# A change to a kernel

A Trainium2 kernel in raw Bass. Each change is traced through the code before it is run; then its result is given, and at the end why.

## The inputs

From the reference program:

~~~python
D_MODEL = 1024
BATCH = 1
SEQ = 128
DEPTH = 1
DEC_BATCH = 1
DEC_SEQ = 512
PAST_LEN = 128
GRID_W = 64
D_RNN = 1024
RNN_HEADS = 16
RNN_HB = D_RNN // RNN_HEADS
CONV_W = 4
RG_C = 8.0
D_POOL = 512
POOL_WINDOWS = (2, 4, 8, 16)
POOL_GROUPS = 4
POOL_GW = D_POOL // POOL_GROUPS
D_IN = 2 * D_RNN + D_POOL + 2 * D_MODEL
PEER_HEADS = 8
PEER_DKEY = 256
PEER_DHALF = PEER_DKEY // 2
N_KEYS = 128
N_EXPERTS = N_KEYS * N_KEYS
PEER_TOPK = 16
PEER_BLOCK = 128
EPS = 1e-6
POS_BASE = 10000.0
kernel_name = 'hybrid_rglru_pool_peer_flow_step'
_drawn_inputs = setup_inputs
def setup_inputs(seed: int = 0) -> dict:
    key = jax.random.key(seed)
    ks = jax.random.split(key, 32)
    f32 = jnp.float32
    def nrm(k, shape, scale):
        return jax.random.normal(k, shape, f32) * scale
    a8 = jax.random.uniform(ks[14], (DEPTH, 2, D_RNN), f32, 0.9, 0.999)
    sig = a8 ** (1.0 / RG_C)
    rg_lambda = jnp.log(sig) - jnp.log1p(-sig)
    return {
        'x_prompt': nrm(ks[0], (BATCH, SEQ, D_MODEL), 1.0),
        'x_sample': nrm(ks[1], (DEC_BATCH, DEC_SEQ, D_MODEL), 1.0),
        'state_rglru': nrm(ks[2], (DEC_BATCH, DEPTH, 2, D_RNN), 0.5),
        'c': nrm(ks[3], (DEC_BATCH, D_MODEL), 1.0),
        'c_ctx': nrm(ks[4], (D_MODEL,), 1.0),
        'norm1_g': 1.0 + nrm(ks[5], (DEPTH, D_MODEL), 0.02),
        'norm2_g': 1.0 + nrm(ks[6], (DEPTH, D_MODEL), 0.02),
        'w_mod': nrm(ks[7], (DEPTH, D_MODEL, 6 * D_MODEL), D_MODEL ** -0.5),
        'b_mod': nrm(ks[8], (DEPTH, 6 * D_MODEL), 0.01),
        'w_in': nrm(ks[9], (DEPTH, D_MODEL, D_IN), D_MODEL ** -0.5),
        'conv_w': nrm(ks[10], (DEPTH, CONV_W, D_RNN), CONV_W ** -0.5),
        'conv_b': nrm(ks[11], (DEPTH, D_RNN), 0.01),
        'rg_wa': nrm(ks[12], (DEPTH, 2, RNN_HEADS, RNN_HB, RNN_HB), RNN_HB ** -0.5),
        'rg_ba': nrm(ks[13], (DEPTH, 2, D_RNN), 0.01),
        'rg_wx': nrm(ks[15], (DEPTH, 2, RNN_HEADS, RNN_HB, RNN_HB), RNN_HB ** -0.5),
        'rg_bx': nrm(ks[16], (DEPTH, 2, D_RNN), 0.01),
        'rg_lambda': rg_lambda,
        'w_up_rnn': nrm(ks[17], (DEPTH, D_RNN, D_MODEL), D_RNN ** -0.5),
        'pool_w': nrm(ks[18], (DEPTH, POOL_GROUPS, POOL_GW, POOL_GW), POOL_GW ** -0.5),
        'pool_b': nrm(ks[19], (DEPTH, D_POOL), 0.01),
        'pool_scale': 1.0 + nrm(ks[20], (DEPTH, D_POOL), 0.02),
        'w_up_pool': nrm(ks[21], (DEPTH, D_POOL, D_MODEL), D_POOL ** -0.5),
        'w_o': nrm(ks[22], (DEPTH, D_MODEL, D_MODEL), D_MODEL ** -0.5),
        'peer_wq': nrm(ks[23], (DEPTH, D_MODEL, PEER_HEADS * PEER_DKEY), D_MODEL ** -0.5),
        'peer_keys': nrm(ks[24], (DEPTH, PEER_HEADS, 2, N_KEYS, PEER_DHALF), PEER_DHALF ** -0.5),
        'peer_u': nrm(ks[25], (DEPTH, N_EXPERTS, D_MODEL), D_MODEL ** -0.5),
        'peer_v': nrm(ks[26], (DEPTH, N_EXPERTS, D_MODEL), 1.0),
        'final_g': 1.0 + nrm(ks[27], (D_MODEL,), 0.02),
    }
def setup_inputs(seed=0):
    import zlib
    import numpy as np
    out = dict(_drawn_inputs(seed))
    spreads = {}
    factors = {'rg_ba': 32.162,
     'rg_bx': 16.334,
     'pool_b': 4.361,
     'pool_scale': 3.482,
     'final_g': 29.426,
     'conv_b': 2.73}
    for name, (base, spread) in spreads.items():
        noise = np.random.default_rng([zlib.crc32(name.encode()), seed]).standard_normal(out[name].shape)
        drawn = base * np.exp(spread * noise) if base else spread * noise
        out[name] = __import__('jax').numpy.asarray(drawn.astype(out[name].dtype))
    for name, factor in factors.items():
        out[name] = (out[name] * factor).astype(out[name].dtype)
    return out
~~~

## The kernel

This version passes the check below. Parts that the changes do not touch are left out, as marked.

~~~python
import concourse.bass as bass
from concourse import mybir
D = 1024
KC = D // 128
TA, TB = 128, 512
T = TA + TB
HALF = T // 2
NT = T // 128
HEADS, TOPK, NKEY = 8, 16, 128
SLOTS = HEADS * TOPK
EPS = 1e-6
RAW, SPL, SBANKS = 4, 2, 2
GAP = 3
W = TA + GAP + TB + 1
WH = W // 2
PADX = 16
PW = PADX + TA + PADX + TB + PADX
BIG = -3.0e38
UR = 4
V_N1, V_N2, V_BMOD, V_CW, V_CB, V_BA, V_BX, V_LAM, V_PB, V_PS, V_FG, V_ST, V_END = (
    0, 8, 16, 64, 96, 104, 120, 136, 152, 156, 160, 168, 184)
NB = 112
NE = 128
B_U, B_V = NB, NB + NE
def products():
    out = [("xp", 0), ("yr", 0), ("xp", 1), ("yr", 1), ("xp", 2), ("gb", 0), ("xp", 3), ("gb", 1), ("xr", 0), ("xr", 1)]
    for m in range(KC):
        out += beside(m)
    out += [("ga", m) for m in range(2, 6)]
    for m in range(KC):
        out.append(("upr", m))
        if m + 6 < KC:
            out.append(("ga", m + 6))
    return out + [("wo", m) for m in range(KC)] + [("wq", m) for m in range(16)]
def beside(m):
    if m == 0:
        return [("xr", 2), ("ga", 0), ("ga", 1), ("upp", 0)]
    if m < 6:
        return [("xr", m + 2), ("yr", m + 1), ("gb", m + 1), ("upp", m)]
    return [("yr", 7), ("gb", 7)] if m == 6 else [("upp", 6), ("upp", 7)]
def after(name, m):
    if name == "ga":
        return [14 + m] if m >= 2 else []
    if name == "upr":
        return [22 + m]
    if name == "wo":
        return [30 + 2 * m, 31 + 2 * m] if m < 2 else [32 + m]
    return []
def stream():
    out = [("mod", m) for m in range(RAW)]
    for name, m in products():
        out.append((name, m))
        out += [("mod", n) for n in after(name, m)]
        if (name, m) == ("wq", 1):
            out += [("mod", 40 + n) for n in range(8)]
    return out
G = {p: n for n, p in enumerate(products())}
POS = {p: n for n, p in enumerate(stream())}
def dram_block(name, m):
    if name == "mod":
        return m if m < 16 else 36 + 8 * ((m - 16) // 4) + 2 * ((m - 16) % 4) + 1
    base, step = {"xp": (16, 1), "xr": (20, 1), "yr": (28, 1), "ga": (36, 8), "upr": (38, 8), "gb": (40, 8),
                  "upp": (42, 8), "wo": (100, 1), "wq": (108, 1)}[name]
    return base + step * m
P_U = len(G)
P_V = P_U + NE
N_PAIR = P_U // 2
MODC = 416
def MODB(m):
    return 0 if 30 <= m < 40 else 1
S_H1, S_PB, S_A, S_MG, S_H2, S_END = 0, 8, 12, 20, 28, 36
def hold(eng, sem, value, settled):
    eng.wait_ge(sem, value)
    eng.sem_inc(settled, 1)
class Chain:
    def __init__(self, eng, sem, settled):
        self.eng, self.sem, self.settled, self.total, self.base, self.n, self.looping = eng, sem, settled, 0, 0, 0, False
    def enter(self, i, per):
        if not self.looping:
            self.total, self.looping = self.total + self.n, True
        self.base, self.n, self.per = i * per + self.total, 0, per
    def leave(self, times):
        assert self.n == self.per, (self.n, self.per)
        self.total += times * self.per
        self.base, self.n, self.looping = self.total, 0, False
    def link(self, ins):
        ins.then_inc(self.sem, 1)
        self.n += 1
    def wait(self):
        if isinstance(self.base, int):
            self.eng.wait_ge(self.sem, self.base + self.n)
        else:
            hold(self.eng, self.sem, self.base + self.n, self.settled)
    def step(self, ins):
        self.link(ins)
        self.wait()
def build(nc, xT, posT, cT, vecs_d, iota_d, invc_d, gw_d, pw_d, keys_d, wblk, ublk, u_tab, v_tab, ident_d, iota128_d, gel_d, gate_d, yT, st_out):
    f32, f32r, u32 = mybir.dt.float32, mybir.dt.float32r, mybir.dt.uint32
    ALU, ACT, AX = mybir.AluOpType, mybir.ActivationFunctionType, mybir.AxisListType
    ds = bass.ds
    keep = []
    def sb(name, shape, dt=f32):
        g = nc.sbuf_tensor(name, shape, dt)
        t = g.__enter__()
        keep.append(g)
        return t
    def free_to(mark):
        while len(keep) > mark:
            keep.pop().__exit__(None, None, None)
    def sem(name):
        return nc.semaphore(name).__enter__()
    x = sb("x", [128, KC, T])
    free_to(0)
    pbHi = sb("pbHi", [128, 4, T], f32r)
    pbLo = sb("pbLo", [128, 4, T], f32r)
    raw = sb("raw", [128, RAW, D])
    wHi = sb("wHi", [128, SPL, D], f32r)
    wLo = sb("wLo", [128, SPL, D], f32r)
    vecs = sb("vecs", [128, V_END])
    ident = sb("ident", [128, 128])
    iota128 = sb("iota128", [128, 128])
    ones = sb("ones", [128, 128])
    iota16 = sb("iota16", [128, 16])
    cvec = sb("cvec", [128, KC * 2])
    csig = sb("csig", [128, KC * 2])
    mod = sb("mod", [128, 48, 2])
    scl1 = sb("scl1", [128, KC, 2])
    scl2 = sb("scl2", [128, KC, 2])
# ... lines 129 to 172 left out
    aLo = sb("aLo", [128, KC, T], f32r)
    sga = [sq[:, m % 2, :] if m < 2 or m >= 6 else sgaA[:, m - 2, :] for m in range(KC)]
    free_to(keys_mark)
    keysT = sb("keysT", [128, 16, NKEY])
# ... lines 177 to 186 left out
    CI = sb("CI", [128, 2, NT * TOPK], u32)
# ... lines 188 to 192 left out
    SC = sb("SC", [128, NT * SLOTS])
# ... lines 194 to 199 left out
    E = sb("E", [128, SLOTS], u32)
# ... lines 201 to 208 left out
    P = [nc.psum_tensor(f"P{b}", [128, 2, 512], f32).__enter__() for b in range(4)]
    names = ("x_ld c_ld pos_ld small_ld keys_ld x_sv x_re tb_ready x_ready ones_ready csig_ready c_ready sq_done sq_used ms_ready std_ready norm_t "
# ... lines 211 to 214 left out
             "w_hi act_held eg_ready gel_free bank_free gmm_done oh_ready sm_ready tr2_done wf_ready "
             "whi_ready wlo_ready sum_done hi_first crow_mm crow_ready crow_tr mod_read").split()
    gel_st = [sem(f"gel_st{j}") for j in range(2)]
    gate_st = [sem(f"gate_st{j}") for j in range(2)]
# ... lines 219 to 227 left out
    def col(j):
        return vecs[:, j:j + 1]
    def vcol(j, n=1):
        return vecs[:, ds(j, n)]
    NSMALL = 5
    def used(eng, name, m):
        pos = POS[name, m]
        eng.wait_ge(raw_used[pos % RAW], pos // RAW)
    def evicted(eng, name, m):
        g = G[name, m]
        eng.wait_ge(psum_free[g % 2], g // 2 + 1)
    def multiplied(eng, name, m):
        eng.wait_ge(s["prod_done"], G[name, m] + 1)
# ... lines 241 to 245 left out
    def _(sp_):
# ... lines 247 to 249 left out
        for n, (name, m) in enumerate(stream()):
            if n == RAW:
                for b in range(12):
                    if b == 4:
                        sp_.dma_start(x[:, :, :], xT).then_inc(s["x_ld"], 16)
                        sp_.dma_start(tb[:, :, 0:TB], posT).then_inc(s["pos_ld"], 16)
                    sp_.dma_start(modraw[:, b, :], wblk[dram_block("mod", RAW + b), :, :]).then_inc(mod_ld[b // 2], 16)
            if n == 6:
                for dst, src in ((invc[:, :, :], invc_d), (poolw[:, :, :], pw_d), (gw[:, :, :], gw_d),
# ... lines 259 to 268 left out
            if RAW <= n < 2 * RAW:
                sp_.wait_ge(s["crow_mm"], (n - RAW) // 2 + 1)
            elif n >= RAW:
                sp_.wait_ge(raw_used[j], n // RAW - 1)
            kk = 512 if name == "upp" else D
            sp_.dma_start(raw[:, j, 0:kk], wblk[dram_block(name, m), :, 0:kk]).then_inc(raw_ld[j], 16)
        with sp_.Fori(0, NE // RAW) as i:
# ... lines 276 to 279 left out
        def value_block(i, j):
            sp_.wait_ge(raw_used[j], i + B_V // RAW - 1)
            sp_.dma_start(raw[:, j, :], v_tab[ds(i * (RAW * 128) + j * 128, 128), :]).then_inc(raw_ld[j], 16)
        def gate_block(i, j):
            if not isinstance(i, int):
                sp_.wait_ge(s["wf_ready"], i * 4 + (j - 3))
            sp_.dma_start(gsr[:, j, 0, 0:TB - 128].rearrange("p (c t) -> p c t", c=6),
                          gate_out[0:6, :, ds(i * 4 + j, 1), :].rearrange("c p a t -> p c (a t)")
                          ).then_inc(gs_ld[j], 16)
            sp_.dma_start(gsr[:, j, 1, :], gel_d[ds(i * 4 + j, 1), :, :].rearrange("a p n -> (a p) n")
                          ).then_inc(gs_ld[j], 16)
# ... lines 291 to 308 left out
    def _(pool):
        def high_of(name, m):
            g, n = G[name, m], POS[name, m]
            pool.wait_ge(raw_ld[n % RAW], n // RAW * 16 + 16)
            pool.tensor_copy(wHi[:, g % 2, :], raw[:, n % RAW, :]).then_inc(s["hi_first"], 1)
        def low_of(name, m):
            g, r, kk = G[name, m], POS[name, m] % RAW, 512 if name == "upp" else D
            if g < 2:
                pool.wait_ge(s["hi_first"], g + 1)
            else:
                pool.wait_ge(s["w_hi"], g + 1)
            pool.tensor_tensor(wLo[:, g % 2, 0:kk], raw[:, r, 0:kk], wHi[:, g % 2, 0:kk].bitcast(f32),
                               ALU.subtract).then_inc(raw_used[r], 1)
        def low(i, prod, j):
            pool.wait_ge(s["w_hi"], i * 4 + (prod + j + 1))
            pool.tensor_tensor(wLo[:, j % 2, :], raw[:, j, :], wHi[:, j % 2, :].bitcast(f32),
                               ALU.subtract).then_inc(raw_used[j], 1)
# ... lines 326 to 332 left out
        def indices(i, base, n, g):
            pool.tensor_copy(Eg[:, g, 0:n], E[:, ds(i * (2 * n) + (base % SLOTS + g * n), n)]).then_inc(s["eg_ready"], 1)
            hold(pool, s["eg_ready"], i * 2 + (g + (1 if base == 0 else SLOTS // 8 + 1)), s["pool_held"])
        def gather(i, base, n, g, j, tab):
            hold(pool, s["row_free"], i * (2 * n) + (base + g * n + j + 1), s["pool_held"])
            pool.indirect_dma_start(out=rows[:, j % UR, :], out_offset=None, in_=tab,
                                    in_offset=bass.IndirectOffsetOnAxis(ap=Eg[:, g, j:j + 1], axis=0)
                                    ).then_inc(row_ld[j % UR], 16)
# ... lines 341 to 355 left out
    def _(pe):
        def cols(t2, k, h):
            return t2[:, k, h * HALF:(h + 1) * HALF]
        def product(name, m, hi, lo, kk=KC, settled=None):
            g = G[name, m]
            used(pe, name, m)
            if g >= 2:
                pe.wait_ge(psum_free[g % 2], g // 2)
            for k in range(kk):
                st = (k == 0)
                if settled is not None:
                    pe.wait_ge(s["lo_ready"], settled + k + 1)
                for a, (w_, xs) in enumerate(((wHi, (hi, lo)), (wLo, (hi,)))):
                    for b, x_ in enumerate(xs):
                        for h in range(2):
                            last = nc.tensor.matmul(P[g % 2][:, h, 0:HALF], w_[:, g % 2, k * 128:(k + 1) * 128],
                                                    cols(x_, k, h), start=(st and a == 0 and b == 0),
                                                    stop=(k == kk - 1 and a == 1))
            last.then_inc(s["prod_done"], 1)
        def norm_sum(n):
            pe.wait_ge(s["sq_used"], (n + 1) * KC)
            for h in range(2):
                last = nc.tensor.matmul(P[2][:, h, 0:HALF], ones[:, :], rstd[:, h * HALF:(h + 1) * HALF],
                                        start=True, stop=True)
            last.then_inc(s["sum_done"], 1)
        def modulation(m):
            n = POS["mod", m]
            pe.wait_ge(raw_ld[n % RAW], n // RAW * 16 + 16)
            for k in range(KC):
                last = nc.tensor.matmul(P[3][:, MODB(m), MODC + m * 2:MODC + m * 2 + 2], raw[:, n % RAW, k * 128:(k + 1) * 128],
                                        cvec[:, 2 * k:2 * k + 2], start=(k == 0), stop=(k == KC - 1))
            last.then_inc(raw_used[n % RAW], 1)
        def pool_matmul(m):
            pe.wait_ge(s["pooled_ready"], m + 1)
            if m > 0:
                pe.wait_ge(s["py_ready"], m)
            for h in range(2):
                last = nc.tensor.matmul(P[2][:, h, 0:HALF], poolw[:, m, :], pooled[:, h * HALF:(h + 1) * HALF],
                                        start=True, stop=True)
            last.then_inc(s["poolmm_done"], 1)
        def modulation_rows(r):
            if r < 2:
                src = raw[:, 2 * r:2 * r + 2, :]
                for j in range(2 * r, 2 * r + 2):
                    pe.wait_ge(raw_ld[j], 16)
            else:
                src = modraw[:, 2 * r - 4:2 * r - 2, :]
                pe.wait_ge(mod_ld[r - 2], 32)
# ... lines 404 to 408 left out
        pe.wait_ge(s["ones_ready"], 1)
        pe.wait_ge(s["c_ready"], 1)
        for r in range(6):
            modulation_rows(r)
        norm_sum(0)
        for r in range(6, 8):
            modulation_rows(r)
        for half in range(2):
            pe.wait_ge(s["crow_ready"], half + 1)
            for m in range(8 * half, 8 * half + 8):
                last = nc.tensor.transpose(P[3][:, 1, MODC + m * 2:MODC + m * 2 + 2], crow[:, m * 128:(m + 1) * 128],
                                           ident[0:2, 0:2])
        last.then_inc(s["crow_tr"], 1)
        product("xp", 0, hHi, hLo, settled=S_H1)
        product("yr", 0, hHi, hLo)
        pe.wait_ge(s["small_ld"], 16 * NSMALL)
        product("xp", 1, hHi, hLo)
        pool_matmul(0)
        product("yr", 1, hHi, hLo)
        product("xp", 2, hHi, hLo)
        pool_matmul(1)
        product("gb", 0, hHi, hLo)
        product("xp", 3, hHi, hLo)
        pool_matmul(2)
        product("gb", 1, hHi, hLo)
        product("xr", 0, hHi, hLo)
        pool_matmul(3)
        product("xr", 1, hHi, hLo)
        def gates(m, d):
            if d == 0:
                pe.wait_ge(s["conv_done"], m + 1)
            if m or d:
                pe.wait_ge(s["sig_done"], 2 * m + d)
            for kind in range(2):
                for h in range(2):
                    last = nc.tensor.matmul(P[2 + kind][:, h, 0:WH], gw[:, (d * 2 + kind) * 8 + m, :],
                                            xc[:, m % 2, h * WH:(h + 1) * WH], start=True, stop=True)
            last.then_inc(s["gates_done"], 1)
        for m in range(KC):
            gates(m, 0)
            for n, (name, b) in enumerate(beside(m)):
                if n == 1:
                    gates(m, 1)
                if name == "upp":
                    product(name, b, pbHi, pbLo, 4)
                else:
                    product(name, b, hHi, hLo)
        def modulations(name, m):
            for n in after(name, m):
                modulation(n)
        for m in range(2, 6):
            product("ga", m, hHi, hLo)
            if m == 2:
                pe.wait_ge(s["sig_done"], 2 * KC)
            modulations("ga", m)
        pe.wait_ge(s["lo_ready"], S_MG)
        for m in range(KC):
            product("upr", m, aHi, aLo)
            modulations("upr", m)
            if m + 6 < KC:
                product("ga", m + 6, hHi, hLo)
                modulations("ga", m + 6)
        for m in range(KC):
            product("wo", m, hHi, hLo, settled=S_MG if m == 0 else None)
            modulations("wo", m)
        norm_sum(1)
        pe.wait_ge(s["mod_read"], 1)
        for m in range(40, 48):
            modulation(m)
        pe.wait_ge(s["keys_ld"], 16)
        def scores(i, j):
            evicted(pe, "wq", i * 4 + j)
            if (i, j) == (0, 1):
                pe.wait_ge(s["mod_read"], 2)
            pr = 2 + j % 2
            if i * 4 + j >= 2:
                pe.wait_ge(s["S_ready"], i * 4 + j - 1)
            for t in range(NT):
                last = nc.tensor.matmul(P[pr][:, t // 4, (t % 4) * 128:(t % 4 + 1) * 128],
                                        qf[j % 2][:, t * 128:(t + 1) * 128],
                                        keysT[:, ds(i * 4 + j, 1), :].rearrange("p a n -> p (a n)"),
                                        start=True, stop=True)
            last.then_inc(s["score_done"], 1)
        product("wq", 0, hHi, hLo, settled=S_H2)
        for i in range(4):
            for j in range(4):
                if i * 4 + j < 15:
                    product("wq", i * 4 + j + 1, hHi, hLo)
                scores(i, j)
        pe.wait_ge(s["S_ready"], 16)
        for k in range(KC):
            last = nc.tensor.transpose(P[2][:, k // 4, (k % 4) * 128:(k % 4 + 1) * 128], hs[:, k, 0:TA], ident[:, :])
        last.then_inc(s["tr_done"], 1)
        pe.wait_ge(psum_free[0], N_PAIR)
        def expert_scores(i, n0, j):
            pe.wait_ge(raw_used[j], i + (B_U + n0) // 4)
            pe.wait_ge(s["gel_free"], i * 4 + (n0 + j + 1))
            for k in range(KC):
                for a, (w_, xs) in enumerate(((wHi, (hHi, hLo)), (wLo, (hHi,)))):
                    for b, x_ in enumerate(xs):
                        last = nc.tensor.matmul(P[0][:, j % 2, :], w_[:, j % 2, k * 128:(k + 1) * 128],
                                                x_[:, k, TA:T], start=(k == 0 and a == 0 and b == 0),
                                                stop=(k == KC - 1 and a == 1))
            last.then_inc(s["prod_done"], 1)
        with pe.Fori(0, NE // 8) as i:
            for j in range(4):
                expert_scores(i, 0, j)
        pe.wait_ge(s["sm_ready"], 1)
        for t in range(4):
            for dst, src in ((P[1][:, 0, :], keysel[:, 0, :]), (P[1][:, 1, :], keysel[:, 1, :]), (P[3][:, 0, :], SC)):
                last = nc.tensor.transpose(dst[:, t * 128:(t + 1) * 128], src[:, (t + 1) * 128:(t + 2) * 128],
                                           ident[:, :])
        last.then_inc(s["tr2_done"], 1)
        with pe.Fori(0, NE // 8) as i:
            for j in range(4):
                expert_scores(i, NE // 2, j)
                for q in range(2):
                    pe.wait_ge(s["oh_ready"], i * 8 + (j * 2 + q + 1))
                    pe.wait_ge(s["bank_free"], i * 8 + (j * 2 + q + 1))
                    for n in range(4):
                        last = nc.tensor.matmul(P[1][:, q, n * 128:(n + 1) * 128], ohB[:, q, n, :], ohA[:, q, n, :],
                                                start=True, stop=True)
                    last.then_inc(s["gmm_done"], 1)
        def values(i, j, first=False, final=False):
            pe.wait_ge(raw_used[j], i + B_V // 4)
            pe.wait_ge(s["wlo_ready"], i * 4 + (j + 1))
            for k in range(KC):
                for a, (w_, xs) in enumerate(((wHi, (wfHi, wfLo)), (wLo, (wfHi,)))):
                    for b, x_ in enumerate(xs):
                        last = nc.tensor.matmul(P[k // 2][:, k % 2, :], w_[:, j % 2, k * 128:(k + 1) * 128],
                                                x_[:, j % 2, :], start=(first and a == 0 and b == 0),
                                                stop=(final and a == 1))
            last.then_inc(s["prod_done"], 1)
        for j in range(4):
            values(0, j, first=(j == 0))
        with pe.Fori(1, NE // 4 - 1) as i:
            for j in range(4):
                values(i, j)
        for j in range(4):
            values(NE // 4 - 1, j, final=(j == 3))
        pe.wait_ge(s["acc_ready"], 1)
        pe.wait_ge(s["x3_ready"], 1)
        for k in range(KC):
            last = nc.tensor.transpose(P[0][:, k // 4, (k % 4) * 128:(k % 4 + 1) * 128],
                                       acc[:, k * 128:(k + 1) * 128], ident[:, :])
        last.then_inc(s["accT_done"], 1)
        norm_sum(2)
    @block.scalar
    def _(act):
        def actf(out, in_, f, **kw):
            return nc.scalar.activation(out, in_, f, **kw)
        def squares(n):
            for k in range(KC):
                c = n * KC + k
                if n == 1:
                    split(G["wo", k] + 2)
                    evicted(act, "wo", k)
                if c >= 2:
                    act.wait_ge(s["sq_used"], c - 1)
                actf(sq[:, k % 2, :], x[:, k, :], ACT.Square).then_inc(s["sq_done"], 1)
        def split(g):
            name, m = products()[g]
            n, kk = POS[name, m], 512 if name == "upp" else D
            act.wait_ge(raw_ld[n % RAW], n // RAW * 16 + 16)
            if g >= 2:
                act.wait_ge(s["prod_done"], g - 1)
            actf(wHi[:, g % 2, 0:kk], raw[:, n % RAW, 0:kk], ACT.Copy).then_inc(s["w_hi"], 1)
        def w_hi(p, j, use, sl):
            act.wait_ge(raw_ld[j], use * 16 + 16)
            act.wait_ge(s["prod_done"], p - 1)
            actf(wHi[:, sl, :], raw[:, j, :], ACT.Copy).then_inc(s["w_hi"], 1)
        def his(n0, n, dst, src, ready, r0):
            with act.Fori(0, n) as k:
                act.wait_ge(ready, k + (r0 + 1))
                actf(dst[:, ds(k, 1), :], src[:, ds(k, 1), :], ACT.Copy).then_inc(s["hi_ready"], 1)
        def normed(n, scl, sh0):
            act.wait_ge(s["ms_ready"], n + 1)
            actf(rstd[:, :], rstd[:, :], ACT.Sqrt).then_inc(s["std_ready"], 1)
            if scl is None:
                return
            act.wait_ge(s["mod_ready"], n + 1)
            with act.Fori(0, KC) as k:
                act.wait_ge(s["norm_t"], k + (n * KC + 1))
                hk = hs[:, ds(k, 1), :].rearrange("p a n -> p (a n)")
                for g, (c0, c1) in enumerate(((0, TA), (TA, T))):
                    last = actf(hk[:, c0:c1], hk[:, c0:c1], ACT.Identity,
                                scale=scl[:, ds(k, 1), g:g + 1].rearrange("p a n -> p (a n)"),
                                bias=mod[:, ds(k + sh0, 1), g:g + 1].rearrange("p a n -> p (a n)"))
                last.then_inc(s["hF_ready"], 1)
                act.wait_ge(s["hF_ready"], k + (n * KC + 1))
                actf(hHi[:, ds(k, 1), :], hs[:, ds(k, 1), :], ACT.Copy).then_inc(s["hi_ready"], 1)
        act.sem_inc(s["w_hi"], 2)
        act.sem_inc(s["gel_free"], 2)
        act.sem_inc(s["bank_free"], 2)
        act.wait_ge(s["c_ld"], 48)
        actf(csig[:, :], cvec[:, :], ACT.Sigmoid).then_inc(s["csig_ready"], 1)
# ... lines 605 to 610 left out
        def halves(t2):
            return t2.rearrange("p (h n) -> p h n", h=2)
        def xp_out(m):
            split(G["xp", m] + 2)
            multiplied(act, "xp", m)
            if m >= 1:
                act.wait_ge(s["pooled_ready"], m)
            pr = G["xp", m] % 2
            for (c0, c1, o) in ((0, TA, PADX), (TA, HALF, 2 * PADX), (HALF, T, 2 * PADX)):
                h = c0 // HALF
                last = actf(px[:, c0 + o:c1 + o], P[pr][:, h, c0 - h * HALF:c1 - h * HALF], ACT.Copy)
            last.then_inc(psum_free[pr], 1)
        def pooled_out(m):
            if m == 0:
                act.wait_ge(s["x_sv"], 16)
            else:
                act.wait_ge(s["lo_ready"], S_PB + m)
            act.wait_ge(s["poolmm_done"], m + 1)
            actf(halves(pyf[:, :]), P[2][:, :, 0:HALF], ACT.Identity,
                 scale=col(V_PS + m), bias=pbias[:, m:m + 1]).then_inc(s["py_ready"], 1)
            act.wait_ge(s["py_ready"], m + 1)
            actf(pbHi[:, m, :], pyf[:, :], ACT.Copy).then_inc(s["hi_ready"], 1)
        def xr_out(m):
            g = G["xr", m]
            split(g + 2)
            multiplied(act, "xr", m)
            if m >= 2:
                act.wait_ge(s["conv_done"], m - 1)
            for (c0, c1, o) in ((0, TA, 2), (TA, HALF, 2 + GAP), (HALF, T, 2 + GAP)):
                h = c0 // HALF
                last = actf(xrp[:, m % 2, c0 + o:c1 + o], P[g % 2][:, h, c0 - h * HALF:c1 - h * HALF], ACT.Copy)
            last.then_inc(psum_free[g % 2], 1)
        def yr_out(m):
            g = G["yr", m]
            split(g + 2)
            multiplied(act, "yr", m)
            if m >= 2:
                act.wait_ge(s["a_ready"], m - 1)
            actf(halves(gy[:, m % 2, :]), P[g % 2][:, :, 0:HALF], ACT.Gelu_apprx_tanh).then_inc(psum_free[g % 2], 1)
        def gb_out(m):
            g = G["gb", m]
            split(g + 2)
            multiplied(act, "gb", m)
            if m >= 2:
                act.wait_ge(s["tb_ready"], m - 1)
            actf(halves(sgb[:, m % 2, :]), P[g % 2][:, :, 0:HALF], ACT.Sigmoid).then_inc(psum_free[g % 2], 1)
        def upp_out(m):
            g = G["upp", m]
            split(g + 2)
            multiplied(act, "upp", m)
            actf(halves(tb[:, m, :]), P[g % 2][:, :, 0:HALF], ACT.Copy).then_inc(psum_free[g % 2], 1)
        def ga_out(m):
            g = G["ga", m]
            split(g + 2)
            multiplied(act, "ga", m)
            if m >= 6:
                act.wait_ge(s["merged_ready"], m - 5)
            actf(halves(sga[m]), P[g % 2][:, :, 0:HALF], ACT.Sigmoid).then_inc(psum_free[g % 2], 1)
        def out_of(name, m):
            {"xr": xr_out, "yr": yr_out, "gb": gb_out, "ga": ga_out, "upp": upp_out}[name](m)
        def sigs(m, d):
            act.wait_ge(s["gates_done"], 2 * m + d + 1)
            if m >= 1:
                act.wait_ge(s["dir_done"], 2 * (m - 1) + d + 1)
            actf(gr[d][:, :, :], P[2][:, :, 0:WH], ACT.Sigmoid, bias=col(V_BA + d * 8 + m)).then_inc(s["act_c"], 1)
            actf(gi[d][:, :, :], P[3][:, :, 0:WH], ACT.Sigmoid, bias=col(V_BX + d * 8 + m)).then_inc(s["sig_done"], 1)
# ... lines 677 to 712 left out
        def merged_hi(k):
            act.wait_ge(s["merged_ready"], k + 1)
            actf(hHi[:, k, :], hs[:, k, :], ACT.Copy).then_inc(s["hi_ready"], 1)
# ... lines 716 to 726 left out
        def q_out(j):
            if j < 14:
                split(G["wq", j] + 2)
            else:
                w_hi(G["wq", j] + 2, j % 2, B_U // RAW, j % 2)
            multiplied(act, "wq", j)
            if j >= 2:
                act.wait_ge(s["score_done"], j - 1)
            actf(qf[j % 2][:, :].rearrange("p (h n) -> p h n", h=2), P[j % 2][:, :, 0:HALF], ACT.Copy
                 ).then_inc(psum_free[j % 2], 1)
        def s_out(j):
            act.wait_ge(s["score_done"], j + 1)
            pr = 2 + j % 2
            S_ = S01[:, j, :] if j < 4 else S27[:, j - 4, :]
            actf(S_[:, 0:512], P[pr][:, 0, :], ACT.Copy)
            actf(S_[:, 512:640], P[pr][:, 1, 0:128], ACT.Copy).then_inc(s["S_ready"], 1)
# ... lines 743 to 749 left out
        def gelu_out(i, n0, j):
            h = j % 2
            jj = (j + 2) % 4
            w_hi(i * 4 + (P_U + n0 + j + 2), jj, i + ((B_U + n0 + j + 2) // 4), h)
            act.wait_ge(s["prod_done"], i * 4 + (P_U + n0 + j + 1))
            if not (isinstance(i, int) and n0 + j < 2):
                act.wait_ge(gel_st[h], i * 32 + (n0 + j) // 2 * 16)
            actf(gel[:, h, :], P[0][:, h, :], ACT.Gelu_apprx_tanh).then_inc(s["gel_free"], 1)
            act.wait_ge(s["gel_free"], i * 4 + (n0 + j + 3))
            act.dma_start(gel_d[ds(i * 4 + (n0 + j), 1), :, :].rearrange("a p n -> (a p) n"), gel[:, h, :]
                          ).then_inc(gel_st[h], 16)
# ... lines 761 to 767 left out
        def gates_out(t, half, kept=False):
            if kept:
                act.wait_ge(gate_st[half], t * 16)
            elif not isinstance(t, int):
                act.wait_ge(gate_st[half], t * 16)
                act.sem_inc(s["act_held"], 1)
            with act.Fori(0, 2) as i:
                for j in range(4):
# ... lines 776 to 782 left out
            if kept:
                return
            act.wait_ge(s["bank_free"], t * 32 + (half * 16 + 18))
            act.dma_start(gate_in[ds(t * 2 + half, 1), :, :].rearrange("a p m -> (a p) m"),
# ... lines 787 to 796 left out
        def value_halves(i, j):
            if not (isinstance(i, int) and j < 2):
                w_hi(i * 4 + (P_V + j), j, i + B_V // 4, j % 2)
            act.wait_ge(s["wf_ready"], i * 4 + (j + 1))
            act.wait_ge(s["prod_done"], i * 4 + (P_V + j - 1))
            actf(wfHi[:, j % 2, :], wf[:, j % 2, :], ACT.Copy).then_inc(s["whi_ready"], 1)
# ... lines 803 to 811 left out
    def _(dve):
        V = nc.vector
        ch = Chain(dve, s["dve_c"], s["dve_held"])
        def los(n0, n, dst, hi, src):
            with dve.Fori(0, n) as k:
                dve.wait_ge(s["hi_ready"], k + (n0 + 1))
                V.tensor_tensor(dst[:, ds(k, 1), :], src[:, ds(k, 1), :], hi[:, ds(k, 1), :].bitcast(f32),
                                ALU.subtract).then_inc(s["lo_ready"], 1)
        def mods(m0, cnt):
            if m0:
                used(dve, "mod", m0 + cnt - 1)
            else:
                dve.wait_ge(s["crow_tr"], 1)
            for g in range(2):
                ch.link(V.tensor_tensor(mod[:, m0:m0 + cnt, g], P[3][:, MODB(m0), MODC + 2 * m0 + g:MODC + 2 * (m0 + cnt):2],
                                        vecs[:, V_BMOD + m0:V_BMOD + m0 + cnt], ALU.add))
            ch.wait()
        def scale(dst, m_sc, vg, ready):
            for g in range(2):
                last = V.scalar_tensor_tensor(out=dst[:, :, g], in0=mod[:, m_sc:m_sc + KC, g], scalar=1.0,
                                              in1=vecs[:, vg:vg + KC], op0=ALU.add, op1=ALU.mult)
            last.then_inc(ready, 1)
        def square_sum(n, k):
            c = n * KC + k
            dve.wait_ge(s["sq_done"], c + 1)
            if k == 0:
                V.tensor_copy(rstd[:, :], sq[:, k % 2, :]).then_inc(s["sq_used"], 1)
            else:
                dve.wait_ge(s["sq_used"], c)
                V.tensor_tensor(rstd[:, :], rstd[:, :], sq[:, k % 2, :], ALU.add).then_inc(s["sq_used"], 1)
        def inv_rms(n):
            dve.wait_ge(s["sum_done"], n + 1)
            V.tensor_scalar(rstd[:, :].rearrange("p (h n) -> p h n", h=2), P[2][:, :, 0:HALF], 1.0 / D, EPS,
                            ALU.mult, ALU.add).then_inc(s["ms_ready"], 1)
            dve.wait_ge(s["std_ready"], n + 1)
            ch.step(V.reciprocal(rstd[:, :], rstd[:, :]))
        def normed(n):
            with dve.Fori(0, KC) as k:
                V.tensor_tensor(hs[:, ds(k, 1), :].rearrange("p a n -> p (a n)"),
                                x[:, ds(k, 1), :].rearrange("p a n -> p (a n)"), rstd[:, :], ALU.mult
                                ).then_inc(s["norm_t"], 1)
# ... lines 853 to 883 left out
        for half in range(2):
            dve.wait_ge(s["crow_mm"], 4 * half + 4)
            V.tensor_copy(crow[:, half * 1024:(half + 1) * 1024].rearrange("p (b n) -> p b n", b=2), P[half][0:2, :, :]
                          ).then_inc(s["crow_ready"], 1)
        mods(0, 16)
        scale(scl1, 8, V_N1, s["mod_ready"])
        normed(0)
        los(S_H1, KC, hLo, hHi, hs)
        dve.wait_ge(s["small_ld"], 16 * NSMALL)
        def pooled_low(m):
            dve.wait_ge(s["hi_ready"], S_PB + m + 1)
            V.tensor_tensor(pbLo[:, m, :], pyf[:, :], pbHi[:, m, :].bitcast(f32), ALU.subtract
                            ).then_inc(s["lo_ready"], 1)
        for m in range(4):
# ... lines 898 to 900 left out
            for lev in range(m + 1):
                a, b = (1, 0) if lev == 0 else (1 << (lev - 1), 1 << (lev - 1))
                if lev == 0:
                    ch.step(V.tensor_tensor(ps1[:, 1:PW], px[:, 0:PW - 1], px[:, 1:PW], ALU.add))
                    lo_, hi_ = 1, PW
                    src, dst = ps1, ps2
                else:
                    ch.step(V.tensor_tensor(dst[:, lo_ + a:hi_ - b], src[:, lo_:hi_ - a - b],
                                            src[:, lo_ + a + b:hi_], ALU.add))
# ... lines 910 to 924 left out
        def conv(m):
            evicted(dve, "xr", m)
            if m >= 2:
                dve.wait_ge(s["gates_done"], 2 * (m - 1))
            o = xc[:, m % 2, :]
            ch.step(V.tensor_scalar(o, xrp[:, m % 2, 0:W], col(V_CW + m), col(V_CB + m), ALU.mult, ALU.add))
            for k in range(1, 4):
                ins = V.scalar_tensor_tensor(out=o, in0=xrp[:, m % 2, k:k + W], scalar=col(V_CW + 8 * k + m), in1=o,
                                             op0=ALU.mult, op1=ALU.add)
                if k < 3:
                    ch.step(ins)
            ins.then_inc(s["conv_done"], 1)
        def flat(t3):
            return t3[:, :, :].rearrange("p h n -> p (h n)")
        def direction(m, d):
            r, i_, t_ = flat(gr[d]), flat(gi[d]), flat(gs[d])
# ... lines 941 to 949 left out
            for g, (c0, c1) in enumerate(((0, TA), (TA + GAP, TA + GAP + TB))):
                init = 0.0 if g == 0 else vecs[:, V_ST + d * 8 + m:V_ST + d * 8 + m + 1]
                if d == 0:
                    o_, a_, b_ = h[:, c0:c1], r[:, c0:c1], t_[:, c0:c1]
                elif c0 == 0:
                    o_, a_, b_ = h[:, c1 - 1::-1], r[:, c1 - 1::-1], t_[:, c1 - 1::-1]
                else:
                    o_, a_, b_ = h[:, c1 - 1:c0 - 1:-1], r[:, c1 - 1:c0 - 1:-1], t_[:, c1 - 1:c0 - 1:-1]
                last = V.tensor_tensor_scan(out=o_, data0=a_, data1=b_, initial=init, op0=ALU.mult, op1=ALU.add)
            last.then_inc(s["dir_done"], 1)
            dve.wait_ge(s["dir_done"], 2 * m + d + 1)
            e = TA - 1 if d == 0 else 0
            ins = V.tensor_copy(stfin[:, d, m:m + 1], h[:, e:e + 1])
            if m == KC - 1 and d == 1:
                ins.then_inc(s["st_ready"], 1)
        def pooled_gate(m):
            evicted(dve, "gb", m)
            evicted(dve, "upp", m)
            V.tensor_tensor(tb[:, m, :], tb[:, m, :], sgb[:, m % 2, :], ALU.mult).then_inc(s["tb_ready"], 1)
        conv(0)
        for m in range(KC):
            if m + 1 < KC:
                conv(m + 1)
            if 1 <= m < 7:
                pooled_gate(m - 1)
            for d in range(2):
                direction(m, d)
            for (c0, c1, o) in ((0, TA, 0), (TA, T, GAP)):
                last = V.tensor_tensor(hs[:, m, c0:c1], hdir[0][:, c0 + o:c1 + o], hdir[1][:, c0 + o:c1 + o], ALU.add)
            ch.step(last)
            evicted(dve, "yr", m)
            V.tensor_tensor(hs[:, m, :], hs[:, m, :], gy[:, m % 2, :], ALU.mult).then_inc(s["a_ready"], 1)
        dve.wait_ge(s["a_ready"], KC)
        los(S_A, KC, aLo, aHi, hs)
        pooled_gate(KC - 2)
        pooled_gate(KC - 1)
        dve.wait_ge(s["tb_ready"], KC)
        dve.wait_ge(s["lo_ready"], S_MG)
        def merged_low(k):
            dve.wait_ge(s["hi_ready"], S_MG + k + 1)
            V.tensor_tensor(hLo[:, k, :], hs[:, k, :], hHi[:, k, :].bitcast(f32), ALU.subtract
                            ).then_inc(s["lo_ready"], 1)
        for m in range(KC):
            g = G["upr", m]
            evicted(dve, "ga", m)
            multiplied(dve, "upr", m)
            V.tensor_tensor(hs[:, m, :].rearrange("p (h n) -> p h n", h=2), P[g % 2][:, :, 0:HALF],
                            sga[m].rearrange("p (h n) -> p h n", h=2), ALU.mult).then_inc(psum_free[g % 2], 1)
            evicted(dve, "upr", m)
            V.tensor_tensor(hs[:, m, :], hs[:, m, :], tb[:, m, :], ALU.add).then_inc(s["merged_ready"], 1)
            if m >= 3:
                merged_low(m - 3)
        for k in range(KC - 3, KC):
            merged_low(k)
        mods(16, 14)
        dve.sem_inc(s["mod_read"], 1)
        dve.wait_ge(s["x_re"], 16)
        for m in range(KC):
            pr = G["wo", m] % 2
            multiplied(dve, "wo", m)
            for (c0, c1, g) in ((0, TA, 0), (TA, HALF, 1), (HALF, T, 1)):
                h = c0 // HALF
                last = V.scalar_tensor_tensor(out=x[:, m, c0:c1], in0=P[pr][:, h, c0 - h * HALF:c1 - h * HALF],
                                              scalar=mod[:, 16 + m, g:g + 1], in1=x[:, m, c0:c1],
                                              op0=ALU.mult, op1=ALU.add)
            last.then_inc(psum_free[pr], 1)
            if m:
                square_sum(1, m - 1)
        square_sum(1, KC - 1)
        inv_rms(1)
        mods(30, 10)
        scale(scl2, 32, V_N2, s["mod_ready"])
        normed(1)
        los(S_H2, KC, hLo, hHi, hs)
        mods(40, 8)
        dve.sem_inc(s["mod_read"], 1)
        HC = NT * TOPK
        keysel4 = keysel[:, :, :].rearrange("p a (t s) -> p a t s", t=NT)
        def scores_of(h, t, p):
            S_ = S01[:, 2 * h + p, :] if h < 2 else S27[:, 2 * h + p - 4, :]
            return S_[:, t * NKEY:(t + 1) * NKEY]
        def place(h, t, k0):
            c = t * SLOTS + h * TOPK + k0
            return SC[:, c:c + 8]
        def search(now, before):
            if now is not None:
                h, t = now
                v, ix = v16[:, t % 2, :, :], i16[:, h % 2, :, t * TOPK:(t + 1) * TOPK]
                for p in range(2):
                    last = V.max(v[:, p, 0:8], scores_of(h, t, p))
            if before is not None:
                hb, tb_ = before
                cx = CI[:, hb % 2, tb_ * TOPK:(tb_ + 1) * TOPK]
                last = V.max(place(hb, tb_, 0), cand[:, :])
            ch.step(last)
            if now is not None:
                for p in range(2):
                    V.max_index(ix[:, p, 0:8], v[:, p, 0:8], scores_of(h, t, p))
                for p in range(2):
                    last = V.match_replace(sw[:, p, :], v[:, p, 0:8], scores_of(h, t, p), BIG)
            if before is not None:
                V.max_index(cx[:, 0:8], place(hb, tb_, 0), cand[:, :])
                last = V.match_replace(cand2[:, :], place(hb, tb_, 0), cand[:, :], BIG)
            ch.step(last)
            if now is not None:
                for p in range(2):
                    last = V.max(v[:, p, 8:16], sw[:, p, :])
            if before is not None:
                last = V.max(place(hb, tb_, 8), cand2[:, :])
            ch.step(last)
            if now is not None:
                for p in range(2):
                    last = V.max_index(ix[:, p, 8:16], v[:, p, 8:16], sw[:, p, :])
            if before is not None:
                last = V.max_index(cx[:, 8:16], place(hb, tb_, 8), cand2[:, :])
            if now is not None:
                last = V.tensor_tensor(cand[:, :].rearrange("p (a b) -> p a b", a=TOPK),
                                       v[:, 0, :].unsqueeze(2).broadcast_to([128, TOPK, TOPK]),
                                       v[:, 1, :].unsqueeze(1).broadcast_to([128, TOPK, TOPK]), ALU.add)
            ch.step(last)
        def select(h):
            V.tensor_copy(i1f[:, :, :], i16[:, h % 2, :, :])
            V.tensor_scalar(ab[:, 0, :], CI[:, h % 2, :], 4, None, ALU.logical_shift_right)
            ch.step(V.tensor_scalar(ab[:, 1, :], CI[:, h % 2, :], 15, None, ALU.bitwise_and))
            ch.step(V.tensor_copy(abf[:, :, :], ab[:, :, :]))
            oh3 = oh[:, :, :].rearrange("p a (c b) -> p (a c) b", b=TOPK)
            ch.step(V.tensor_tensor(oh3, abf[:, :, :].rearrange("p a c -> p (a c)").unsqueeze(2).broadcast_to(
                [128, 2 * HC, TOPK]), iota16[:, :].unsqueeze(1).broadcast_to([128, 2 * HC, TOPK]), ALU.is_equal))
            o4 = oh[:, :, :].rearrange("p a (t k b) -> p (a t) k b", t=NT, k=TOPK)
            i4 = i1f[:, :, :].rearrange("p a (t b) -> p (a t) b", t=NT).unsqueeze(2).broadcast_to(
                [128, 2 * NT, TOPK, TOPK])
            ch.step(V.tensor_tensor(o4, o4, i4, ALU.mult))
            for p in range(2):
                last = V.tensor_reduce(keysel4[:, p, :, h * TOPK:(h + 1) * TOPK],
                                       oh[:, p, :].rearrange("p (t k b) -> p t k b", t=NT, k=TOPK), AX.X, ALU.add)
            last.then_inc(s["head_done"], 1)
        before = None
        for h in range(HEADS):
            dve.wait_ge(s["S_ready"], 2 * h + 2)
            for t in range(NT):
                search((h, t), before)
                before = (h, t)
                if t == 0 and h > 0:
                    select(h - 1)
        search(None, before)
        select(HEADS - 1)
        dve.wait_ge(s["head_done"], HEADS)
        sc3 = SC[:, :].rearrange("p (g k) -> p g k", k=TOPK)
        scm3 = SCm[:, :].rearrange("p (g k) -> p g k", k=TOPK)
        V.tensor_tensor(scm3, sc3, sc3[:, :, 0:1].broadcast_to([128, NT * HEADS, TOPK]), ALU.subtract
                        ).then_inc(s["scm_ready"], 1)
        V.scalar_tensor_tensor(out=E[:, :], in0=keysel[:, 0, 0:SLOTS], scalar=float(NKEY), in1=keysel[:, 1, 0:SLOTS],
                               op0=ALU.mult, op1=ALU.add).then_inc(s["e_ready"], 1)
        dve.wait_ge(s["exp_ready"], 1)
        ch.step(V.tensor_reduce(den[:, :], sc3, AX.X, ALU.add))
        ch.step(V.reciprocal(den[:, :], den[:, :]))
        V.tensor_tensor(sc3, sc3, den[:, :].unsqueeze(2).broadcast_to([128, NT * HEADS, TOPK]), ALU.mult
                        ).then_inc(s["sm_ready"], 1)
        dve.sem_inc(s["row_free"], UR)
        dve.wait_ge(s["tr2_done"], 1)
        V.tensor_copy(keysel[:, :, TA:T], P[1][:, :, :])
        ch.step(V.tensor_copy(SC[:, TA:T], P[3][:, 0, :]))
        dve.wait_ge(s["htok_ready"], 1)
        def dots(i, g):
            dve.wait_ge(row_ld[g % UR], i * 32 + (g // UR * 16 + 16))
            V.scalar_tensor_tensor(out=rows[:, g % UR, :], in0=rows[:, g % UR, :], scalar=1.0, in1=htok[:, :],
                                   op0=ALU.mult, op1=ALU.mult, accum_out=actv[:, ds(i * 8 + g, 1)]
                                   ).then_inc(s["row_free"], 1)
        def low(i, j):
            dve.wait_ge(s["w_hi"], i * 4 + (P_U + NE // 2 + j + 1))
            V.tensor_tensor(wLo[:, j % 2, :], raw[:, j % 4, :], wHi[:, j % 2, :].bitcast(f32), ALU.subtract
                            ).then_inc(raw_used[j % 4], 1)
        def one_hots(i, final=False):
            for j in range(4):
                for q in range(2):
                    dve.wait_ge(s["bank_free"], i * 8 + (j * 2 + q + 1))
                    for n in range(4):
                        c = i * 32 + (TA + j * 8 + q * 4 + n)
                        V.tensor_scalar(ohB[:, q, n, :], iota128[:, :],
                                        keysel[:, 1:2, ds(c, 1)].rearrange("p a n -> p (a n)"), None, ALU.is_equal)
                        last = V.tensor_scalar(ohA[:, q, n, :], iota128[:, :],
                                               keysel[:, 0:1, ds(c, 1)].rearrange("p a n -> p (a n)"),
                                               SC[:, ds(c, 1)], ALU.is_equal, ALU.mult)
                    last.then_inc(s["oh_ready"], 1)
                for g in (2 * j - 2, 2 * j - 1):
                    if not (isinstance(i, int) and i == 0 and g < 0):
                        dots(i, g)
                if not (final and j >= 2):
                    low(i, j + 2)
        low(0, 0)
        low(0, 1)
        one_hots(0)
        with dve.Fori(1, NE // 8 - 1) as i:
            one_hots(i)
        one_hots(NE // 8 - 1, final=True)
        for g in range(-2, 0):
            dots(NE // 8, g)
        dve.wait_ge(s["row_free"], SLOTS + UR)
        V.memset(accB[:, :], 0.0).then_inc(s["act_ready"], 1)
        ch.link(V.memset(acc[:, :], 0.0))
        dve.wait_ge(s["gel_ready"], 1)
        ch.step(V.tensor_tensor(wgt[:, :], wgt[:, :], SC[:, 0:SLOTS], ALU.mult))
        def weigh(i, g):
            dve.wait_ge(row_ld[g % UR], i * 16 + (SLOTS // UR * 16 + g // UR * 16 + 16))
            dve.wait_ge(s["row_free"], i * 4 + (SLOTS + UR + g - 1))
            a_ = acc[:, :] if g % 2 == 0 else accB[:, :]
            V.scalar_tensor_tensor(out=a_, in0=rows[:, g % UR, :], scalar=wgt[:, ds(i * 4 + g, 1)], in1=a_,
                                   op0=ALU.mult, op1=ALU.add).then_inc(s["row_free"], 1)
        def expert_weights(i):
            for j in range(4):
                dve.wait_ge(gs_ld[j], i * 32 + 32)
                V.tensor_tensor(wf[:, j % 2, 0:TB - 128], gsr[:, j, 0, 0:TB - 128], gsr[:, j, 1, 0:TB - 128], ALU.mult)
                V.tensor_tensor(wf[:, j % 2, TB - 128:TB].rearrange("p (c t) -> p c t", c=2),
                                stage[:, :, ds(i * 4 + j, 1), :].rearrange("p c a t -> p c (a t)"),
# ... lines 1164 to 1179 left out
        for k in range(KC):
            last = V.scalar_tensor_tensor(out=x[:, k, TA:T], in0=P[k // 2][:, k % 2, :], scalar=mod[:, 40 + k, 1:2],
                                          in1=x[:, k, TA:T], op0=ALU.mult, op1=ALU.add)
        last.then_inc(s["x3_ready"], 1)
        dve.wait_ge(s["accT_done"], 1)
        for k in range(KC):
            last = V.scalar_tensor_tensor(out=x[:, k, 0:TA], in0=P[0][:, k // 4, (k % 4) * 128:(k % 4 + 1) * 128],
                                          scalar=mod[:, 40 + k, 0:1], in1=x[:, k, 0:TA], op0=ALU.mult, op1=ALU.add)
        last.then_inc(s["x3_ready"], 1)
        for k in range(KC):
# ... lines 1190 to 1197 left out
def layout(inputs):
# ... lines 1199 to 1201 left out
    def feat(v, n):
        return v.reshape(n, 128).T
    def blocks(w, order=None):
        K, M = w.shape
        b = w.reshape(K // 128, 128, M // 128, 128).transpose(2, 1, 0, 3).reshape(M // 128, 128, K)
        return b
    x_all = np.concatenate([a["x_prompt"][0], a["x_sample"][0]], 0)
    xT = x_all.T.reshape(KC, 128, T).transpose(1, 0, 2)
# ... lines 1210 to 1212 left out
    cc = np.tile(np.arange(gridw, dtype=np.float32), TB // gridw)
# ... lines 1214 to 1246 left out
    out = dict(xT=xT, posT=posT, cT=cT, vecs=vecs, iota=iota, invc=invc, gw=gw, pw=pw, keysT=keysT, wblk=w_all, ublk=ub,
               u_tab=a["peer_u"][0], v_tab=a["peer_v"][0], ident=np.eye(128, dtype=np.float32),
               iota128=np.broadcast_to(np.arange(128, dtype=np.float32), (128, 128)))
    return {k: c_(v, dtype=np.float32) for k, v in out.items()}
def kernel(**inputs):
    import numpy as np
# ... lines 1253 to 1257 left out
    args = [nc.dram_tensor("in_" + n, a.shape, f32, kind="ExternalInput").ap() for n, a in arrays.items()]
    args.append(nc.dram_tensor("gel_scratch", (NE, 128, TB), f32, kind="Internal").ap())
    args.append(nc.dram_tensor("gate_scratch", (NE, 128, TB), f32, kind="Internal").ap())
    args.append(nc.dram_tensor("yT", (128, KC, T), f32, kind="ExternalOutput").ap())
    args.append(nc.dram_tensor("st", (128, 2, KC), f32, kind="ExternalOutput").ap())
# ... lines 1263 to 1265 left out
    st = np.asarray(got["st"]).transpose(1, 2, 0).reshape(1, 1, 2, D)
    return (np.ascontiguousarray(y[None, :TA]), np.ascontiguousarray(y[None, TA:]), np.ascontiguousarray(st))
~~~

## The check

Each version is built for the chip and then run in the instruction-level simulator with its race detector on. The run must end, and the outputs must be finite and agree with the reference within bounds. A version can fail by a data race, a semaphore race, a deadlock, NaN or inf, wrong values, a read of memory that it has not written, or a refusal by the build. The simulator fills memory that was never written with NaN and refuses most reads of bytes that still belong to an earlier tile. The race detector takes semaphore waits and drains, with what follows from them, as order. Queue order serves between TensorE's matmuls and transposes, except in the row-tile case below; on another engine it does not order a compute instruction's write after an earlier compute instruction's read, whatever the distance. It also counts as data races, when nothing orders them, two engines on one PSUM bank and 32-partition quadrant, reads included; two matmuls from different row tiles of one tiling mode into one bank and quadrant; and two Pool instructions in which different Q7 cores both read or both write the same 16 partitions, the cores being counted from each operand's start partition. A wait on an engine's compute instruction covers its earlier compute instructions. Most reads of SBUF or PSUM bytes last written under another tensor's name are refused, padding included.

## Change 1, to the kernel above

~~~diff
--- before.py
+++ after.py
@@ -45,14 +45,19 @@
         return [22 + m]
     if name == "wo":
         return [30 + 2 * m, 31 + 2 * m] if m < 2 else [32 + m]
+    if name == "wq":
+        return [43 + m] if 1 <= m < 5 else []
     return []
 def stream():
     out = [("mod", m) for m in range(RAW)]
     for name, m in products():
         out.append((name, m))
-        out += [("mod", n) for n in after(name, m)]
         if (name, m) == ("wq", 1):
-            out += [("mod", 40 + n) for n in range(8)]
+            out += [("mod", 40 + n) for n in range(4)]
+        if name != "wq":
+            out += [("mod", n) for n in after(name, m)]
+        elif m >= 2:
+            out += [("mod", n) for n in after(name, m - 1)]
     return out
 G = {p: n for n, p in enumerate(products())}
 POS = {p: n for n, p in enumerate(stream())}
@@ -473,13 +478,11 @@
             modulations("wo", m)
         norm_sum(1)
         pe.wait_ge(s["mod_read"], 1)
-        for m in range(40, 48):
+        for m in range(40, 44):
             modulation(m)
         pe.wait_ge(s["keys_ld"], 16)
         def scores(i, j):
             evicted(pe, "wq", i * 4 + j)
-            if (i, j) == (0, 1):
-                pe.wait_ge(s["mod_read"], 2)
             pr = 2 + j % 2
             if i * 4 + j >= 2:
                 pe.wait_ge(s["S_ready"], i * 4 + j - 1)
@@ -494,6 +497,7 @@
             for j in range(4):
                 if i * 4 + j < 15:
                     product("wq", i * 4 + j + 1, hHi, hLo)
+                    modulations("wq", i * 4 + j + 1)
                 scores(i, j)
         pe.wait_ge(s["S_ready"], 16)
         for k in range(KC):
@@ -1021,8 +1025,6 @@
         scale(scl2, 32, V_N2, s["mod_ready"])
         normed(1)
         los(S_H2, KC, hLo, hHi, hs)
-        mods(40, 8)
-        dve.sem_inc(s["mod_read"], 1)
         HC = NT * TOPK
         keysel4 = keysel[:, :, :].rearrange("p a (t s) -> p a t s", t=NT)
         def scores_of(h, t, p):
@@ -1093,6 +1095,7 @@
                     select(h - 1)
         search(None, before)
         select(HEADS - 1)
+        mods(40, 8)
         dve.wait_ge(s["head_done"], HEADS)
         sc3 = SC[:, :].rearrange("p (g k) -> p g k", k=TOPK)
         scm3 = SCm[:, :].rearrange("p (g k) -> p g k", k=TOPK)
~~~

### Trace

1. The diff, hunk by hunk.
- `after` gains a "wq" case: m = 1..4 gives mod 44..47.
- `stream()` puts mod 40..43 behind wq1, and `after(name, m - 1)` behind wq2..wq5, which are mod 44..47. This touches `POS`, the `raw` slots, `raw_ld` and `raw_used`.
- PE runs only mod 40..43 before wq0, and `scores` loses `wait_ge(s["mod_read"], 2)`.
- The wq loop gains `modulations("wq", i * 4 + j + 1)` after the product, writing P[3] bank 1.
- DVE loses `mods(40, 8)` and its `sem_inc(mod_read)` after `los(S_H2...)`.
- DVE gains `mods(40, 8)` after `select(HEADS - 1)`.

2. Stream length. Products number 76. Modulation blocks number 4 + 32 = 36, both before and after. The total is 112 = NB, so `B_U` still matches. wq0 sits at 88. After it come wq1 89, mod40 90, mod41 91, mod42 92, mod43 93, wq2 94, mod44 95, wq3 96, mod45 97, wq4 98, mod46 99, wq5 100, mod47 101, wq6 102.

3. Could the loads and PE wait on each other? A load at n waits `raw_used[j], n // RAW - 1`, the use of n-4.
- mod42 (92) needs the low of wq0, and mod43 (93) needs the low of wq1. The splits of wq0 and wq1 come from `squares(1)` with k = 6 and 7, before PE needs them.
- mod44 (95) needs mod41 and is met when PE finishes mod41.
- mod45 (97) needs mod43. The load at 96 needs mod42. Both precede wq0.
- mod46 (99) needs mod44. The load at 98 needs the low of wq2, whose split is in `q_out(0)` and needs only product wq0.
- mod47 (101) needs mod45. The load at 100 needs the low of wq3, split in `q_out(1)`. PE reaches mod47 after product wq4, so wq3 is long past.
No cycle appears in the printed waits.

4. `raw_used` and `raw_ld` as counters. Slot 3 is used by mod41 (91), mod44 (95), mod46 (99), then wq7 (103). Each load waits for the previous use, so the increments from PE and Pool on one slot are serial. `mods(40, 8)` waits `raw_used[101 % 4 = 1] >= 25`, which only the increment of mod47 brings about; later increments merely pass it. No ambiguity results.

5. Does the late DVE read still find its data? mod 40..47 occupy P[3][:, 1, 496:512]. Scores for odd j write P[3] bank 0 and, for t = 4, bank 1 columns 0:128. The columns are disjoint. A `start=True` there clears only the written bits of the bank, not the data, as the Trainium skill's PSUM page states. Each modulation group of 8 matmuls is contiguous on PE, so no open group loses its bits. The values survive.

6. Is the late DVE read alone on its bank? It follows searches that waited `S_ready` 16, so every s_out read is finished and so is every score. Next PE writes P[2], P[0], and, after `sm_ready`, P[1] and P[3] bank 0. `sm_ready` comes from DVE after `mods`. The read's chain wait closes it.

7. Does the removed `mod_read` 2 leave anything exposed? It kept scores(1), the first score written to P[3], behind the DVE read of bank 1. The read now comes after all scores, so that purpose is gone. `mod_read` 1 still precedes mod40, so the DVE read in `mods(16, 14)` is finished. `mods(30, 10)` reads bank 0. It precedes the `normed(1)` output, which wq0 needs, and so precedes scores(1).

8. The new writers beside ACT's readers. `s_out(j)` reads `P[pr][:, 1, 0:128]`, with pr = 3 for odd j. The PE order by hand is:
- wq1, mod44, scores 0 (P[2])
- wq2, mod45, scores 1 (P[3])
- wq3, mod46, scores 2 (P[2])
- wq4, mod47, scores 3 (P[3]).
mod44 and mod45 come before any score in P[3], so ACT is not yet there.

9. Is mod46 ordered after ACT's `s_out(1)`? `s_out(1)` starts after `score_done` 2, given by scores(1). The waits PE passes from there to mod46 are:
- `used(wq3)`: `raw_used[0]`, from Pool's `low_of`, which waits `w_hi` of wq3. That split is the first thing in `q_out(1)`.
- `psum_free[1] >= 63 // 2 = 31`: g is 63 for wq3, so this is the eviction of wq1 (g = 61), the increment ending `q_out(1)`.
- `raw_ld[3]` for position 99: SP waited on mod44's use and, at 98, on the low of wq2, which rests on `q_out(0)`.
scores(1) itself waited `evicted(pe, "wq", 1)`, so `q_out(1)` ended before scores(1), and `s_out(1)` comes later still. None of these waits follows `s_out(1)`.

10. The wait that would cover it is `S_ready >= 2`, which is only in scores(3). scores(2) asks for `S_ready >= 1`, and even that stands after mod46. The ACT read of P[3] bank 1 by `s_out(1)` and the PE write of P[3][:, 1, 508:510] by mod46 (416 + 92 = 508) are therefore unordered. Both span all four quadrants. The Trainium skill's PSUM page says that two engines on one bank and quadrant collide even on disjoint columns. The length of product wq3 makes an overlap in time unlikely, but it is not an order.

11. mod47 follows product wq4, which waits for the eviction of wq2 in `q_out(2)`. Whether `s_out(1)` stands before that on ACT is in unprinted lines, so this one is left open. mod46 does not depend on it.

12. Ranking. Loads, counters, data retention and the final DVE read all close. The pair mod46 and `s_out(1)` has no ordering wait on any schedule, so the forecast is a data race reported as a PSUM bank conflict on P[3] bank 1. It should come before any wrong value could show.

Verdict before the run: it fails with a data race (chance of passing: 6 in 100).

### Result

The version failed with a data race.

~~~text
PsumBankConflict: PSUM bank conflict (core 0): PE WRITE(P3) and the earlier Activation READ(P3) both use PSUM bank 7, partitions 0-31, and nothing orders them: the earlier instruction is Activation instruction #295 and engine PE is only synchronized with Activation instructions through #289.
Prior Instruction I-6484 : ACT Activation out=[dt.float32@S01_set+1152:[[2560, 128], [1, 128]]] in=[dt.float32@P3_set+512:[[1024, 128], [1, 128]], 0, 1, 0] func=ActivationFunctionType.Copy  update:S[S_ready]++1
Current Instruction I-4438 :  PE Matmult wait:S[raw_ld3]>=400 out=[dt.float32@P3_set+1020:[[1024, 128], [1, 2]]] in=[dt.float32@cvec_set:[[16, 128], [1, 2]], dt.float32@raw_set+3072:[[4096, 128], [1, 128]]] start_tensor_calc=True stop_tensor_calc=False tile_size=(128, 128) tile_position=(0, 0) 
~~~

## Trying a fix

Steps 9 and 10 found it: P3+1020 with raw_ld3 >= 400 is mod46 (position 99), and S01+1152 is s_out(1), Activation #295, beyond #289. PE needs S_ready >= 2 before mod46; queue order then covers mod47, left open in step 11.

~~~diff
--- before.py
+++ after.py
@@ -498,4 +498,6 @@
                 if i * 4 + j < 15:
                     product("wq", i * 4 + j + 1, hHi, hLo)
+                    if (i, j) == (0, 2):
+                        pe.wait_ge(s["S_ready"], 2)
                     modulations("wq", i * 4 + j + 1)
                 scores(i, j)
~~~

S_ready 2 is the increment on the second copy of s_out(1), so both modulations start after the read of P3 bank 1; scores(3) writes that bank only later. The new risk is a deadlock: s_out(1) needs scores(1), already queued on PE, plus ACT work ahead of it in unprinted lines, likely q_out(2), which needs product wq2 and load 98. Neither needs mod46. The late mods(40, 8) remains ordered by S_ready 16, so passing is likely. Chance of passing: 90 in 100.

The patched version passed the check.

The run confirms that a wait for `S_ready` 2 closes the conflict without a deadlock, in the simulator; the patched version was not run on a chip. The patch cures the fault, for the order it adds is real, and the whole change stays. It gives up some overlap: mod46 and all that PE issues after it, scores(2) and product wq4 included, now wait for the end of `s_out(1)`, where scores(2) itself asks only for `S_ready` 1. Whether the eviction waits of scores(2) and product wq4 already held them there depends on the left-out ACT order. The ACT order in the forecast, likely `q_out(2)` ahead, was guessed at left-out lines. No other printed place needs mending.

## Why change 1 failed

The deciding rule is on the Trainium skill's PSUM page: two engines on one bank and quadrant collide, reads included and disjoint columns too. Before the change PE ran mod 40 to 47 ahead of product wq0, and so ahead of every score and every `s_out` read. On a chip, harm would need the two accesses to overlap in time; how often that happens is not run.

The trace in hindsight. Steps 9 and 10 decided it and hold. The recount agrees: 76 products plus 36 modulations give 112, wq3 has g = 63 with wait 31, and mod46 sits at position 99. Step 11 left mod47 open because the ACT call order is left out; in the patched version mod47 follows the wait for `S_ready` 2 by queue order. The pass also supports steps 5 to 7, since the late `mods(40, 8)` and the dropped `mod_read` wait remain unchanged.

To carry over. When matmuls that share a PSUM bank and quadrant with another engine's reads or writes, even at disjoint columns, are moved, check that waits, direct or through other engines, order each one against every such access. A wait that stands later in the same queue, as the one for `S_ready` 2 in scores(3) did, does not cover a matmul issued before it.
